# A change to a kernel

A Trainium2 kernel in Tile for eight cores. Each change is traced through the code before it is run; then its result is given, and at the end why.

## The inputs

From the reference program:

~~~python
D_MODEL = 1024
BATCH = 1
SEQ = 1024
DEPTH = 1
DEC_BATCH = 1
DEC_SEQ = 1024
PAST_LEN = 128
GRID_W = 64
D_ATTN = D_MODEL // 2
HEAD_DIM = 64
N_Q_HEADS = D_ATTN // HEAD_DIM
N_KV_HEADS = 2
Q_PER_KV = N_Q_HEADS // N_KV_HEADS
KV_WIDTH = N_KV_HEADS * HEAD_DIM
Q_BLOCK = 128
ROPE_THETA = 10000.0
ROPE_SECTION = HEAD_DIM // 2
QK_EPS = 1e-6
D_LRU = D_MODEL - D_ATTN
N_LRU_HEADS = 8
LRU_HEAD_DIM = D_LRU // N_LRU_HEADS
CONV_WIDTH = 4
CONV_LEFT = CONV_WIDTH // 2
LRU_C = 8.0
D_MIX = D_ATTN + D_LRU
D_IN_PROJ = D_ATTN + 2 * KV_WIDTH + 2 * D_LRU
N_GROUPS = 4
EXPERTS_PER_GROUP = 4
N_EXPERTS = N_GROUPS * EXPERTS_PER_GROUP
TOP_K = 2
D_EXPERT = 256
LN_EPS = 1e-5
DEEPNORM_ALPHA = (2.0 * DEPTH) ** 0.25
DEEPNORM_BETA = (8.0 * DEPTH) ** -0.25
kernel_name = 'hymba_rglru_axial_gqa_hmoe_encoder'
~~~

The reference program's inputs, by name, type and shape, before any split over the cores:

~~~text
x_prompt: bfloat16 [1, 1024, 1024]
x_sample: bfloat16 [1, 1024, 1024]
ln_in_g: bfloat16 [1024]
ln_in_b: bfloat16 [1024]
w_in: bfloat16 [1, 1024, 1792]
conv_w: bfloat16 [1, 4, 512]
conv_b: bfloat16 [1, 512]
lru_wa: bfloat16 [1, 2, 8, 64, 64]
lru_ba: bfloat16 [1, 2, 8, 64]
lru_wx: bfloat16 [1, 2, 8, 64, 64]
lru_bx: bfloat16 [1, 2, 8, 64]
lru_lambda: bfloat16 [1, 2, 512]
q_norm_g: bfloat16 [1, 64]
k_norm_g: bfloat16 [1, 64]
attn_out_g: bfloat16 [1, 512]
lru_out_g: bfloat16 [1, 512]
w_out: bfloat16 [1, 1024, 1024]
ln1_g: bfloat16 [1, 1024]
ln1_b: bfloat16 [1, 1024]
router_wg: bfloat16 [1, 1024, 4]
router_bg: bfloat16 [1, 4]
router_we: bfloat16 [1, 1024, 4, 4]
router_be: bfloat16 [1, 4, 4]
exp_w1: bfloat16 [1, 16, 1024, 256]
exp_w3: bfloat16 [1, 16, 1024, 256]
exp_w2: bfloat16 [1, 16, 256, 1024]
ln2_g: bfloat16 [1, 1024]
ln2_b: bfloat16 [1, 1024]
~~~

## The kernel

This version passes the check below. Parts that the changes do not touch are left out, as marked.

~~~python
from contextlib import ExitStack
import ml_dtypes
import numpy as np
import concourse.bass as bass
import concourse.libnrt as ln
import concourse.replica_groups as rg
from concourse import mybir
from concourse.libnrt import PhysicalAddress
BF = mybir.dt.bfloat16
F16 = mybir.dt.float16
U32 = mybir.dt.uint32
F32 = mybir.dt.float32
ACT = mybir.ActivationFunctionType
ALU = mybir.AluOpType
AX = mybir.AxisListType
GROUPS = [list(range(8))]
ALPHA = 2.0 ** 0.25
NCH = 3
def input_shard_spec():
    return {}
def _route_consts():
    p = np.arange(128)
# ... lines 23 to 28 left out
    ones = np.ones((128, 16))
    cf = np.concatenate([sel, tok, thr, iota, big, ones], 1).astype(np.float32)
    tri = (p[:, None] <= p[None, :]).astype(np.float32)
    one = np.ones((128, 128), np.float32)
    return cf, np.stack([tri, one], 1).astype(ml_dtypes.bfloat16)
def _targets(arm):
    r = arm.logical % 8
    base = arm.logical - r
    def phys(k):
        return PhysicalAddress.from_phys(ln.logical_to_physical_core_id(base + k, arm.node_id_4), arm.pa.node_id)
    t = phys(0)
    def mask(k):
        return rg.get_dma_mask_from_physical(phys(k).phys, t.phys)
    return r, t, mask
def _tables():
    S = 1024
    half = 16
    inv = 10000.0 ** (-np.arange(half, dtype=np.float64) / half)
    t = np.arange(S)
    ang_r = (t // 64)[:, None] * inv
    ang_c = (t % 64)[:, None] * inv
    cos = np.zeros((64, S))
    sin = np.zeros((64, S))
    for sec, a in ((0, ang_r), (1, ang_c)):
        for hf in range(2):
            r = slice(sec * 32 + hf * 16, sec * 32 + hf * 16 + 16)
            cos[r] = np.cos(a).T
            sin[r] = np.sin(a).T
    cs = np.stack([np.concatenate([cos, cos]), np.concatenate([sin, sin])], 1)
    rot = np.zeros((128, 128))
    for m in range(128):
# ... lines 60 to 62 left out
        else:
            rot[m - 16, m] = 1.0
    mats = np.zeros((128, 6, 128))
    mats[:, 0] = np.eye(128)
    mats[:, 1] = rot
    for h in range(2):
        mats[64 * h:64 * h + 64, 2, 64 * h:64 * h + 64] = 1.0 / 64
    for m in range(128):
        mats[m % 64, 3, m] = 1.0
        mats[:64, 4, m] = rot[:64, m % 64]
        mats[:64, 5, m] = 1.0 / 64
    return cs.astype(ml_dtypes.bfloat16), mats.astype(ml_dtypes.bfloat16)
def kernel(tc, ins, outs):
    nc = tc.nc
    cs_np, mats_np = _tables()
    cs_d = nc.inline_tensor(cs_np, "rope_tab")
    mats_d = nc.inline_tensor(mats_np, "const_mats")
    cf_np, rm_np = _route_consts()
    cf_d = nc.inline_tensor(cf_np, "route_cols")
    rm_d = nc.inline_tensor(rm_np, "route_mats")
    pid = nc.partition_id()
    j = pid // 2
    seq = pid % 2
    kvh = pid // 4
    es = ExitStack()
    with es:
        cst = es.enter_context(tc.sbuf_pool(name="cst", bufs=1))
        dram = es.enter_context(tc.tile_pool(name="drm", bufs=1, space=bass.MemoryType.DRAM))
        wp = es.enter_context(tc.sbuf_pool(name="wp", bufs=1))
        eab = ExitStack()
        ab = eab.enter_context(tc.sbuf_pool(name="ab", bufs=1))
        cc_ = eab.enter_context(tc.sbuf_pool(name="cp", bufs=1))
        ea = ExitStack()
        pA = ea.enter_context(tc.sbuf_pool(name="pA", bufs=1))
        wrk = ea.enter_context(tc.sbuf_pool(name="wA", bufs=2))
        xs = pA.tile([128, 8, 1024], BF, name="xs")
        xp_r = ins["x_prompt"][0].rearrange("(t p) d -> p t d", p=128)
        xq_r = ins["x_sample"][0].rearrange("(t p) d -> p t d", p=128)
        mats = cst.tile([128, 6, 128], BF, name="mats")
        vr = ab.tile([53, 128], BF, name="vr")
        row = lambda ap, n: ap.rearrange("(c p) -> c p", p=n)
        for q in range(4):
            sl = slice(2 * q, 2 * q + 2)
            nc.sync.dma_start(out=xs[:, sl, :], in_=xp_r[:, sl, :], cond=seq < 1)
            nc.sync.dma_start(out=xs[:, sl, :], in_=xq_r[:, sl, :], cond=seq > 0)
        nc.gpsimd.dma_start(out=mats[:], in_=mats_d[:])
        nc.gpsimd.dma_start(out=vr[0:8, :], in_=row(ins["ln_in_g"][:], 128))
        nc.gpsimd.dma_start(out=vr[8:16, :], in_=row(ins["ln_in_b"][:], 128))
        w_in = pA.tile([128, 8, 512], BF, name="w_in")
        wr = ins["w_in"][0].rearrange("(c p) n -> p c n", p=128)
        nc.sync.dma_start(out=w_in[:, :, 128:192], in_=wr[:, :, bass.ds(kvh * 64 + 512, 64)])
        nc.sync.dma_start(out=w_in[:, :, 192:256], in_=wr[:, :, bass.ds(kvh * 64 + 640, 64)])
        nc.sync.dma_start(out=w_in[:, :, 0:128], in_=wr[:, :, bass.ds(j * 128, 128)])
        nc.sync.dma_start(out=w_in[:, :, 256:384], in_=wr[:, :, bass.ds(j * 128 + 768, 128)])
        nc.sync.dma_start(out=w_in[:, :, 384:512], in_=wr[:, :, bass.ds(j * 128 + 1280, 128)])
        ident = mats[:, 0, :]
        ident32 = cst.tile([128, 128], F32, name="ident32")
        nc.gpsimd.dma_start(out=vr[35:36, 0:64], in_=ins["q_norm_g"][:, :])
# ... lines 121 to 124 left out
        nc.gpsimd.dma_start(out=vr[20:24, :], in_=row(ins["lru_out_g"][0], 128))
        nc.gpsimd.dma_start(out=vr[24:28, :], in_=ins["conv_w"][0][:, bass.ds(j * 128, 128)])
        nc.gpsimd.dma_start(out=vr[28:29, :], in_=ins["conv_b"][:, bass.ds(j * 128, 128)])
        nc.gpsimd.dma_start(out=vr[29:31, :], in_=ins["lru_ba"][0].rearrange("a h i -> a (h i)")[:, bass.ds(j * 128, 128)])
        nc.gpsimd.dma_start(out=vr[31:33, :], in_=ins["lru_bx"][0].rearrange("a h i -> a (h i)")[:, bass.ds(j * 128, 128)])
        nc.gpsimd.dma_start(out=vr[33:35, :], in_=ins["lru_lambda"][0][:, bass.ds(j * 128, 128)])
        nc.gpsimd.dma_start(out=vr[37:45, :], in_=row(ins["ln1_g"][0], 128))
        nc.gpsimd.dma_start(out=vr[45:53, :], in_=row(ins["ln1_b"][0], 128))
        cs = pA.tile([128, 2, 1024], BF, name="cs")
        nc.sync.dma_start(out=cs[:], in_=cs_d[:])
        lw = ab.tile([128, 4, 128], BF, name="lw")
        nc.gpsimd.memset(lw[:], 0.0)
        for k, nm in enumerate(("lru_wa", "lru_wx")):
            src = ins[nm][0].rearrange("a (g h) i o -> g i a h o", h=2)
            for h in range(2):
                nc.sync.dma_start(
                    out=lw[64 * h:64 * h + 64, 2 * k:2 * k + 2, 64 * h:64 * h + 64],
                    in_=src[bass.ds(j, 1), :, :, h, :].rearrange("g i a o -> (g i) a o"))
        xh = pA.tile([128, 2, 1024], BF, name="xh")
        nc.sync.dma_start(out=xh[0:64], in_=ins["x_prompt"][0].rearrange("(h t) d -> t h d", h=2)[bass.ds(pid * 64, 64)])
        nc.sync.dma_start(out=xh[64:128], in_=ins["x_sample"][0].rearrange("(h t) d -> t h d", h=2)[bass.ds(pid * 64, 64)])
        bcI = pA.tile([128, 2, 1024], BF, name="bcI")
        nc.sync.dma_start(out=bcI[:, 0, :], in_=ins["ln_in_g"][:].partition_broadcast(128))
        nc.sync.dma_start(out=bcI[:, 1, :], in_=ins["ln_in_b"][:].partition_broadcast(128))
        w_out = cc_.tile([128, 8, 1024], BF, name="w_out")
        nc.sync.dma_start(out=w_out[:], in_=ins["w_out"][0].rearrange("(c p) n -> p c n", p=128))
        rw = cst.tile([128, 8, 20], BF, name="rw")
        nc.sync.dma_start(out=rw[:, :, 0:4], in_=ins["router_wg"][0].rearrange("(c p) n -> p c n", p=128))
        nc.sync.dma_start(out=rw[:, :, 4:20], in_=ins["router_we"][0].rearrange("(c p) g e -> p c (g e)", p=128))
        rb = cst.tile([128, 20], BF, name="rb")
        nc.sync.dma_start(out=rb[:, 0:4], in_=ins["router_bg"][0].partition_broadcast(128))
        nc.sync.dma_start(out=rb[:, 4:20], in_=ins["router_be"][0].rearrange("g e -> (g e)").partition_broadcast(128))
        cf = cst.tile([128, 188], F32, name="cf")
        nc.sync.dma_start(out=cf[:], in_=cf_d[:])
        rm = cst.tile([128, 2, 128], BF, name="rm")
        nc.sync.dma_start(out=rm[:], in_=rm_d[:])
        bc = cst.tile([128, 4, 1024], BF, name="bc")
        for i, nm in enumerate(("ln1_g", "ln1_b", "ln2_g", "ln2_b")):
            nc.sync.dma_start(out=bc[:, i, :], in_=ins[nm][0].partition_broadcast(128))
        w13 = wp.tile([128, 4, 8, 512], BF, name="w13")
        w2 = wp.tile([128, 4, 2, 1024], BF, name="w2")
        for e in range(4):
            sl1 = lambda nm: ins[nm][0][bass.ds(j * 4 + e, 1)].rearrange("e (c p) n -> p (e c) n", p=128)
            nc.sync.dma_start(out=w13[:, e, :, 0:256], in_=sl1("exp_w1"))
            nc.sync.dma_start(out=w13[:, e, :, 256:512], in_=sl1("exp_w3"))
            nc.sync.dma_start(out=w2[:, e], in_=sl1("exp_w2"))
        eps5 = cst.tile([128, 1], F32, name="eps5")
        nc.vector.memset(eps5[:], 1e-5)
        eps6 = cst.tile([128, 1], F32, name="eps6")
        nc.vector.memset(eps6[:], 1e-6)
        RSQ = ACT.Abs_reciprocal_sqrt
        def ln_stats(pool, src, nm):
            st = pool.tile([128, 2, 6], F32, name=nm + "st")
            for q in range(2):
                nc.vector.bn_stats(out=st[:, q, :], in_=src[:, 512 * q:512 * q + 512])
            mv = pool.tile([128, 2], F32, name=nm + "mv")
            nc.vector.bn_aggr(out=mv[:], in_=st[:].rearrange("p a b -> p (a b)"))
            rs = pool.tile([128, 2], F32, name=nm + "rs")
            nc.scalar.activation(out=rs[:, 0:1], in_=mv[:, 1:2], func=RSQ, bias=eps5[:])
            nc.vector.tensor_scalar(out=rs[:, 1:2], in0=mv[:, 0:1], scalar1=rs[:, 0:1], scalar2=-1.0, op0=ALU.mult, op1=ALU.mult)
            return rs
        qraw = ab.tile([128, 1024], BF, name="qraw")
        kvr = ab.tile([128, 1024], BF, name="kvr")
        xl = ab.tile([128, 1028], BF, name="xl")
        yr = ab.tile([128, 1024], BF, name="yr")
        q0 = ab.tile([128, 1024], BF, name="q0")
        q1 = ab.tile([128, 1024], BF, name="q1")
        k0 = ab.tile([128, 1024], BF, name="k0")
        k1 = ab.tile([128, 1024], BF, name="k1")
        vaug = ab.tile([128, 8, 65], BF, name="vaug")
        hres = cc_.tile([128, 2, 1024], F32, name="hres")
# ... lines 196 to 202 left out
        V = cst.tile([128, 53], F32, name="V")
        vcol = lambda i: V[:, i:i + 1]
        with tc.psum_pool(name="psA", bufs=1) as pa:
            vt0 = pa.tile([128, 16], BF, name="vt0", tag="tr", bufs=2)
            nc.tensor.transpose(vt0[:], vr[0:16, :], ident[0:16, 0:16])
            nc.vector.tensor_copy(out=V[:, 0:16], in_=vt0[:])
            xn = xs
            hT = pA.tile([128, 8, 1024], BF, name="hT")
            rm4 = pA.tile([128, 3, 128], BF, name="rm4")
            cwd = ab.tile([128, 4, 128], BF, name="cwd")
            def rope(half, raw, rows, rotm, diag, onesm, d0, d1):
                sl = slice(512 * half, 512 * half + 512)
                sq = wrk.tile([128, 512], BF, name="sq")
                nc.scalar.activation(out=sq[0:rows], in_=raw[0:rows, sl], func=ACT.Square)
                ss = pa.tile([128, 512], F32, name="ss", tag="pj", bufs=6)
                nc.tensor.matmul(ss[:], lhsT=onesm[0:rows, :], rhs=sq[0:rows, :], start=True, stop=True)
                rst = wrk.tile([128, 512], F32, name="rst")
                nc.scalar.activation(out=rst[:], in_=ss[:], func=RSQ, bias=eps6[:])
                rc = wrk.tile([128, 512], BF, name="rc")
                nc.vector.tensor_tensor(out=rc[0:rows], in0=raw[0:rows, sl], in1=cs[0:rows, 0, sl], op=ALU.mult)
                rs_ = wrk.tile([128, 512], BF, name="rs_")
                nc.vector.tensor_tensor(out=rs_[0:rows], in0=raw[0:rows, sl], in1=cs[0:rows, 1, sl], op=ALU.mult)
                rt = pa.tile([128, 512], F32, name="rt", tag="pj", bufs=6)
                nc.tensor.matmul(rt[:], lhsT=diag[0:rows, :], rhs=rc[0:rows, :], start=True, stop=False)
                nc.tensor.matmul(rt[:], lhsT=rotm[0:rows, :], rhs=rs_[0:rows, :], start=False, stop=True)
                nc.vector.tensor_tensor(out=d0[0:64, sl], in0=rt[0:64], in1=rst[0:64], op=ALU.mult)
                nc.vector.tensor_tensor(out=d1[64:128, sl], in0=rt[64:128], in1=rst[64:128], op=ALU.mult)
            diag4 = pA.tile([128, 2, 128], BF, name="diag4")
            for half in range(2):
                mv = wrk.tile([128, 4, 2], F32, name="mvA")
                sm = wrk.tile([128, 2, 2], F32, name="smA")
                for t in range(4):
                    src = xs[:, 4 * half + t, :]
                    if t % 2 == 0:
                        st = wrk.tile([128, 2, 6], F32, name="stA")
                        for q in range(2):
                            nc.vector.bn_stats(out=st[:, q, :], in_=src[:, 512 * q:512 * q + 512])
                        nc.vector.bn_aggr(out=mv[:, t, :], in_=st[:].rearrange("p a b -> p (a b)"))
                    else:
                        jk = wrk.tile([128, 1024], BF, name="jk", bufs=1)
                        nc.scalar.activation(out=jk[:], in_=src, func=ACT.Identity, scale=1.0 / 1024, accum_out=mv[:, t, 0:1])
                        nc.scalar.activation(out=jk[:], in_=src, func=ACT.Square, scale=1.0 / 32, accum_out=sm[:, t // 2, 0:1])
                        nc.vector.tensor_scalar(out=sm[:, t // 2, 1:2], in0=mv[:, t, 0:1], scalar1=mv[:, t, 0:1], scalar2=None, op0=ALU.mult)
                        nc.vector.tensor_tensor(out=mv[:, t, 1:2], in0=sm[:, t // 2, 0:1], in1=sm[:, t // 2, 1:2], op=ALU.subtract)
                rs = wrk.tile([128, 4], F32, name="rsA")
                for p_ in range(2):
                    nc.scalar.activation(out=rs[:, 2 * p_:2 * p_ + 2], in_=mv[:, 2 * p_:2 * p_ + 2, 1], func=RSQ, bias=eps5[:])
                for t in range(4):
                    nc.vector.tensor_scalar(out=xn[:, 4 * half + t, :], in0=xs[:, 4 * half + t, :], scalar1=mv[:, t, 0:1], scalar2=rs[:, t:t + 1], op0=ALU.subtract, op1=ALU.mult)
                sl = slice(512 * half, 512 * half + 512)
                for c in range(8):
                    tp = pa.tile([128, 512], BF, name="tp", tag="tr", bufs=2)
                    for t in range(4):
                        nc.tensor.transpose(tp[:, 128 * t:128 * t + 128], xn[:, 4 * half + t, 128 * c:128 * c + 128], ident)
                    if c % 2 == 0:
                        nc.scalar.activation(out=hT[:, c, sl], in_=tp[:], func=ACT.Identity, scale=vcol(c), bias=vcol(8 + c))
                    else:
                        nc.vector.tensor_scalar(out=hT[:, c, sl], in0=tp[:], scalar1=vcol(c), scalar2=vcol(8 + c), op0=ALU.mult, op1=ALU.add)
                if half == 0:
                    vt1 = pa.tile([128, 53], BF, name="vt1", tag="tr", bufs=2)
                    nc.tensor.transpose(vt1[:], vr[:], ident[0:53, 0:53])
                    nc.vector.tensor_copy(out=V[:, 16:53], in_=vt1[:, 16:53])
                    for i, (src, g_) in enumerate(((1, 35), (4, 36))):
                        nc.vector.tensor_scalar(out=rm4[:, i, :], in0=mats[:, src, :], scalar1=vcol(g_), scalar2=None, op0=ALU.mult)
                    for i, (src, g_) in enumerate(((0, 35), (3, 36))):
                        nc.vector.tensor_scalar(out=diag4[:, i, :], in0=mats[:, src, :], scalar1=vcol(g_), scalar2=None, op0=ALU.mult)
                    for q in range(4):
                        nc.gpsimd.tensor_scalar(out=cwd[:, q, :], in0=ident, scalar1=vcol(24 + q), scalar2=None, op0=ALU.mult)
                for m in (1, 0, 2, 3):
                    pj = pa.tile([128, 512], F32, name="pj", tag="pj", bufs=6)
                    for c in range(8):
                        nc.tensor.matmul(pj[:], lhsT=w_in[:, c, 128 * m:128 * m + 128], rhs=hT[:, c, sl], start=c == 0, stop=c == 7)
                    if m == 0:
                        nc.scalar.copy(out=qraw[:, sl], in_=pj[:])
                    elif m == 1:
                        nc.vector.tensor_copy(out=kvr[:, sl], in_=pj[:])
                    elif m == 2:
                        nc.vector.tensor_copy(out=xl[:, 2 + 512 * half:2 + 512 * half + 512], in_=pj[:])
                    else:
                        nc.scalar.copy(out=yr[:, sl], in_=pj[:])
                rope(half, kvr, 64, rm4[:, 1, :], diag4[:, 1, :], mats[:, 5, :], k0, k1)
                rope(half, qraw, 128, rm4[:, 0, :], diag4[:, 0, :], mats[:, 2, :], q0, q1)
                vt = pa.tile([128, 4, 64], BF, name="vt", tag="tr", bufs=2)
                for t in range(4):
                    nc.tensor.transpose(vt[:, t, :], kvr[64:128, 512 * half + 128 * t:512 * half + 128 * t + 128], mats[64:128, 0, 64:128])
                nc.vector.tensor_copy(out=vaug[:, 4 * half:4 * half + 4, 0:64], in_=vt[:])
            nc.gpsimd.tensor_copy(out=ident32[:], in_=ident)
            nc.gpsimd.tensor_scalar(out=bcI[:, 1, :], in0=bcI[:, 1, :], scalar1=ALPHA, scalar2=None, op0=ALU.mult)
            for half in range(2):
                rs = ln_stats(wrk, xh[:, half, :], "lnH")
                nc.gpsimd.tensor_scalar(out=rs[:], in0=rs[:], scalar1=ALPHA, scalar2=None, op0=ALU.mult)
                nc.scalar.activation(out=hres[:, half, :], in_=xh[:, half, :], func=ACT.Identity, scale=rs[:, 0:1], bias=rs[:, 1:2])
                nc.gpsimd.tensor_tensor(out=hres[:, half, :], in0=hres[:, half, :], in1=bcI[:, 0, :], op=ALU.mult)
                nc.gpsimd.tensor_tensor(out=hres[:, half, :], in0=hres[:, half, :], in1=bcI[:, 1, :], op=ALU.add)
            for c in range(8):
                nc.gpsimd.tensor_scalar(out=w_out[:, c, :], in0=w_out[:, c, :], scalar1=vcol(16 + c), scalar2=None, op0=ALU.mult)
            Wg = cst.tile([128, 8, 20], F32, name="Wg")
            Wb = cst.tile([128, 8, 20], F32, name="Wb")
            for c in range(8):
                nc.gpsimd.tensor_scalar(out=Wg[:, c, :], in0=rw[:, c, :], scalar1=vcol(37 + c), scalar2=None, op0=ALU.mult)
                nc.gpsimd.tensor_scalar(out=Wb[:, c, :], in0=rw[:, c, :], scalar1=vcol(45 + c), scalar2=None, op0=ALU.mult)
        ea.close()
        eb = ExitStack()
        wrk = eb.enter_context(tc.sbuf_pool(name="wB", bufs=1, reuse_waits="tile"))
        mT = ab.tile([128, 2, 8, 2, 64], BF, name="mT")
        rT = [cc_.tile([128, 2, 8, 64], BF, name=f"rT{h}") for h in range(2)]
        with tc.psum_pool(name="psB", bufs=1, reuse_waits="tile") as pb:
            sp = cst.tile([128, 2], F32, name="sp")
            sp2 = cst.tile([128, 2], F32, name="sp2")
            lam = V[:, 33:35]
            nc.vector.tensor_scalar(out=sp[:], in0=lam, scalar1=-1.0, scalar2=None, op0=ALU.mult)
            nc.vector.tensor_tensor(out=sp2[:], in0=sp[:], in1=lam, op=ALU.max)
            nc.vector.tensor_scalar(out=sp[:], in0=sp[:], scalar1=0.0, scalar2=None, op0=ALU.max)
            nc.scalar.activation(out=sp2[:], in_=sp2[:], func=ACT.Exp, scale=-1.0)
            nc.scalar.activation(out=sp2[:], in_=sp2[:], func=ACT.Ln, bias=1.0)
            nc.vector.tensor_tensor(out=sp[:], in0=sp[:], in1=sp2[:], op=ALU.add)
            p4 = cst.tile([128, 2], F32, name="p4")
            n4 = cst.tile([128, 2], F32, name="n4")
            n8 = cst.tile([128, 2], F32, name="n8")
            nc.vector.tensor_scalar(out=p4[:], in0=sp[:], scalar1=4.0, scalar2=None, op0=ALU.mult)
            nc.vector.tensor_scalar(out=n4[:], in0=sp[:], scalar1=-4.0, scalar2=None, op0=ALU.mult)
            nc.vector.tensor_scalar(out=n8[:], in0=sp[:], scalar1=-8.0, scalar2=None, op0=ALU.mult)
            hb = cst.tile([128, 4], F32, name="hb")
            nc.vector.tensor_scalar(out=hb[:], in0=V[:, 29:33], scalar1=0.5, scalar2=None, op0=ALU.mult)
            yg = wrk.tile([128, 1024], BF, name="yg")
            xc = wrk.tile([128, 1024], BF, name="xc")
            pc = pb.tile([128, 1024], F32, name="pc", tag="s", bufs=3)
            for half in range(2):
                for q in range(4):
                    nc.tensor.matmul(pc[:, 512 * half:512 * half + 512], lhsT=cwd[:, q, :], rhs=xl[:, 512 * half + q:512 * half + q + 512], start=q == 0, stop=q == 3)
            nc.scalar.activation(out=xc[:], in_=pc[:], func=ACT.Identity, bias=vcol(28))
            nc.scalar.activation(out=yg[:], in_=yr[:], func=ACT.Gelu_apprx_tanh)
            ths, tis, tts, avs, a2s, ws, hs = [], [], [], [], [], [], []
            for d in range(2):
                th = wrk.tile([128, 1024], F32, name=f"th{d}")
                ti = wrk.tile([128, 1024], BF, name=f"ti{d}")
                for k, dst in ((0, th), (1, ti)):
                    pg = pb.tile([128, 1024], F32, name="pg", tag="s", bufs=3)
                    for half in range(2):
                        nc.tensor.matmul(pg[:, 512 * half:512 * half + 512], lhsT=lw[:, 2 * k + d, :], rhs=xc[:, 512 * half:512 * half + 512], start=True, stop=True)
                    nc.scalar.activation(out=dst[:], in_=pg[:], func=ACT.Tanh, scale=0.5, bias=hb[:, 2 * k + d:2 * k + d + 1])
                nc.gpsimd.tensor_tensor(out=ti[:], in0=ti[:], in1=xc[:], op=ALU.mult)
                nc.gpsimd.tensor_tensor(out=ti[:], in0=ti[:], in1=xc[:], op=ALU.add)
                ths.append(th)
                tis.append(ti)
            for d in range(2):
                tt = wrk.tile([128, 1024], BF, name=f"tt{d}")
                nc.scalar.activation(out=tt[:], in_=ths[d][:], func=ACT.Tanh, scale=p4[:, d:d + 1], bias=p4[:, d:d + 1])
                tts.append(tt)
            for d in range(2):
                a2 = wrk.tile([128, 1024], BF, name=f"a2{d}")
                nc.scalar.activation(out=a2[:], in_=ths[d][:], func=ACT.Exp, scale=n8[:, d:d + 1], bias=n8[:, d:d + 1])
                nc.vector.scalar_tensor_tensor(out=tts[d][:], in0=a2[:], scalar=1.0, in1=tts[d][:], op0=ALU.add, op1=ALU.mult)
            for d in range(2):
                av = ths[d]
                nc.scalar.activation(out=av[:], in_=ths[d][:], func=ACT.Exp, scale=n4[:, d:d + 1], bias=n4[:, d:d + 1])
            for d in range(2):
                nc.scalar.activation(out=tts[d][:], in_=tts[d][:], func=ACT.Sqrt, scale=0.25)
            for d in range(2):
                av, u = ths[d], tis[d]
                nc.vector.tensor_tensor(out=u[:], in0=u[:], in1=tts[d][:], op=ALU.mult)
                h_ = wrk.tile([128, 1024], F32, name=f"h{d}")
                if d == 0:
                    nc.vector.tensor_tensor_scan(out=h_[:], data0=av[:], data1=u[:], initial=0.0, op0=ALU.mult, op1=ALU.add)
                else:
                    nc.vector.tensor_tensor_scan(out=h_[:, ::-1], data0=av[:, ::-1], data1=u[:, ::-1], initial=0.0, op0=ALU.mult, op1=ALU.add)
                hs.append(h_)
            nc.gpsimd.tensor_tensor(out=hs[0][:], in0=hs[0][:], in1=hs[1][:], op=ALU.add)
            for half in range(2):
                nc.vector.tensor_tensor(out=mT[:, half, :, 1, :], in0=hs[0][:, 512 * half:512 * half + 512].rearrange("p (r t) -> p r t", r=8),
                                        in1=yg[:, 512 * half:512 * half + 512].rearrange("p (r t) -> p r t", r=8), op=ALU.mult)
            mx = ab.tile([128, 2, 8], BF, name="mx")
            def rowmax(half, h):
                rows = slice(0, 64) if h == 0 else slice(64, 128)
                qh, kh = (q0, k0) if h == 0 else (q1, k1)
                for t in range(4 * half, 4 * half + 4):
                    s1 = pb.tile([128, 1024], F32, name="s1", tag="s", bufs=3)
# ... lines 380 to 382 left out
                mr = pb.tile([1, 512], F32, name="mr", tag="tp", bufs=1)
# ... lines 384 to 387 left out
            for half in range(2):
                on = wrk.tile([128, 4, 128], BF, name=f"on{half}")
                for h in range(2):
                    rowmax(half, h)
                for h in range(2):
                    crow = slice(0, 65) if h == 0 else slice(0, 128)
                    qh, kh = (q0, k0) if h == 0 else (q1, k1)
                    pt = wrk.tile([128, 8, 512], BF, name="pt", bufs=2)
                    for kp in range(4):
                        st = pb.tile([128, 2, 512], F32, name="st", tag="s", bufs=3)
                        for q in range(2):
                            kt = 2 * kp + q
                            nc.tensor.matmul(st[:, q, :], lhsT=kh[crow, 128 * kt:128 * kt + 128], rhs=qh[crow, 512 * half:512 * half + 512], start=True, stop=True)
                        nc.scalar.activation(out=pt[:, 2 * kp:2 * kp + 2, :], in_=st[:], func=ACT.Exp, scale=0.125)
                    for t in range(4):
                        o = pb.tile([128, 65], F32, name="o", tag="o", bufs=1)
                        for kt in range(8):
                            nc.tensor.matmul(o[:], lhsT=pt[:, kt, 128 * t:128 * t + 128], rhs=vaug[:, kt, :], start=kt == 0, stop=kt == 7)
                        rc = wrk.tile([128, 1], F32, name="rco", bufs=2)
                        nc.vector.reciprocal(out=rc[:], in_=o[:, 64:65])
                        nc.vector.tensor_scalar(out=on[:, t, 64 * h:64 * h + 64], in0=o[:, 0:64], scalar1=rc[:], scalar2=None, op0=ALU.mult)
                tpo = pb.tile([128, 4, 128], BF, name="tpo", tag="tp", bufs=1)
# ... lines 410 to 417 left out
        nrow = [cc_.tile([128, 1024], BF, name=f"nrow{h}") for h in range(2)]
        flg = cst.tile([128, 2, 8], F32, name="flg")
        aF = cst.tile([128, 8, 2, 8], F32, name="aF")
        hall = dram.tile([2, 8, 128, 1024], BF, name="hall")
        one_c = cst.tile([128, 1], BF, name="one_c")
        nc.vector.memset(one_c[:], 1.0)
        one32 = cst.tile([128, 128], F32, name="one32")
        nc.gpsimd.memset(one32[:], 1.0)
        sC = eb.enter_context(tc.sbuf_pool(name="sC", bufs=2, reuse_waits="tile"))
        with tc.psum_pool(name="psC", bufs=1, reuse_waits="tile") as pp:
            cb = pp.tile([128, 2, 20], F32, name="cb", tag="lg", bufs=1)
# ... lines 429 to 431 left out
            csb = cst.tile([128, 2, 20], F32, name="csb")
            nc.vector.tensor_copy(out=csb[:, 0, :], in_=cb[:, 0, :])
            nc.vector.tensor_tensor(out=csb[:, 1, :], in0=cb[:, 1, :], in1=rb[:], op=ALU.add)
            def bcast_rows(cc, half):
                inc = cc.remote_dma_broadcast_einops(hall[half], nrow[half][:], remote_sem=cc.sems[0], repeat="R p f -> S R p f")
                cc.wait_inc(cc.sems[0], inc, acquire=[hall[half]])
            for half in range(2):
                r_ = rT[half]
                sqm = sC.tile([128, 2, 8, 64], BF, name="sqm")
                nc.vector.tensor_tensor(out=sqm[:], in0=r_[:], in1=r_[:], op=ALU.mult)
                ssp = pp.tile([128, 2], F32, name="ssp", tag="m", bufs=1)
# ... lines 443 to 447 left out
                rr = sC.tile([128, 2], F32, name="rr")
                nc.scalar.activation(out=rr[:], in_=ssp[:], func=RSQ, scale=1.0 / 512, bias=eps5[:])
                m1 = sC.tile([128, 1024], F32, name="m1")
                for a in (1, 0):
                    po = pp.tile([128, 1024], F32, name=f"po{a}", tag=f"po{a}", bufs=1)
# ... lines 453 to 456 left out
                tp = pp.tile([128, 8, 128], F32, name="tpc", tag="tr", bufs=1)
                m1T = sC.tile([128, 8, 128], F32, name="m1T", bufs=1)
# ... lines 459 to 465 left out
                lg = pp.tile([128, 20], F32, name="lg", tag="lg", bufs=1)
                for c in range(8):
                    nc.tensor.matmul(lg[:], lhsT=m1T[:, c, :], rhs=Wg[:, c, :], start=c == 0, stop=c == 7)
                L = sC.tile([128, 20], F32, name="L")
                nc.vector.scalar_tensor_tensor(out=L[:], in0=csb[:, 0, :], scalar=rs[:, 1:2], in1=csb[:, 1, :], op0=ALU.mult, op1=ALU.add)
                nc.vector.scalar_tensor_tensor(out=L[:], in0=lg[:], scalar=rs[:, 0:1], in1=L[:], op0=ALU.mult, op1=ALU.add)
                gm = sC.tile([128, 4], F32, name="gm")
                nc.vector.reduce_max(out=gm[:, 0:1], in_=L[:, 0:4], axis=AX.X, negate=True)
                ge = sC.tile([128, 4], F32, name="ge")
# ... lines 475 to 477 left out
                es_ = sC.tile([128, 4, 4], F32, name="es_")
                nc.vector.tensor_tensor(out=es_[:], in0=L[:, 4:20].rearrange("p (g e) -> p g e", g=4), in1=oh.unsqueeze(2).to_broadcast([128, 4, 4]), op=ALU.mult)
                el = sC.tile([128, 4], F32, name="el")
                nc.vector.reduce_sum(out=el[:], in_=es_[:].rearrange("p g e -> p e g"), axis=AX.X)
                nc.vector.reduce_max(out=gm[:, 2:3], in_=el[:], axis=AX.X, negate=True)
                t1_ = sC.tile([128, 4], F32, name="t1_")
# ... lines 484 to 486 left out
                ee = sC.tile([128, 4], F32, name="ee")
                nc.scalar.activation(out=ee[:], in_=el[:], func=ACT.Exp, bias=gm[:, 2:3])
                sm = sC.tile([128, 1], F32, name="sm")
# ... lines 490 to 505 left out
        recv = cm.tile([128, 8, NCH, 1024], BF, name="recv")
        ridx = cm.tile([128, 8, 8], U32, name="ridx")
# ... lines 508 to 513 left out
        gidx = cm.tile([128, 8], U32, name="gidx")
        sidx = cm.tile([128, 8], U32, name="sidx")
        with tc.psum_pool(name="psR", bufs=1, reuse_waits="tile") as pr:
            selm = cm.tile([128, 1], F32, name="selm")
            nc.vector.tensor_copy(out=selm[:], in_=sel_c[:, bass.ds(seq, 1)])
            mk = cm.tile([128, 2, 8, 1], BF, name="mk")
            nc.vector.tensor_scalar(out=mk[:], in0=aF[:].rearrange("p r h g -> p h r g")[:, :, :, bass.ds(j, 1)], scalar1=selm[:], scalar2=None, op0=ALU.mult)
            mkf = mk[:].rearrange("p h r g -> p (h r g)")
            cum = pr.tile([128, 2, 16], F32, name="cum")
            nc.tensor.matmul(cum[:, 0, :], lhsT=rm[:, 0, :], rhs=mkf, start=True, stop=True)
            nc.tensor.matmul(cum[:, 1, :], lhsT=rm[:, 1, :], rhs=mkf, start=True, stop=True)
            inc_ = cm.tile([128, 16], F32, name="inc_")
            nc.vector.tensor_tensor_scan(out=inc_[:], data0=ones_c, data1=cum[:, 1, :], initial=0.0, op0=ALU.mult, op1=ALU.add)
            pos = cm.tile([128, 16], F32, name="pos")
# ... lines 528 to 530 left out
            ge_ = cm.tile([128, 16, 9], F32, name="ge_")
            nc.vector.tensor_tensor(out=ge_[:], in0=pos[:].unsqueeze(2).to_broadcast([128, 16, 9]), in1=thr_c.unsqueeze(1).to_broadcast([128, 16, 9]), op=ALU.is_ge)
            ai = cm.tile([128, 16], F32, name="ai")
            nc.vector.reduce_sum(out=ai[:], in_=ge_[:, :, 1:9], axis=AX.X)
            bp = cm.tile([128, 16], F32, name="bp")
            nc.vector.scalar_tensor_tensor(out=bp[:], in0=ai[:], scalar=-128.0, in1=pos[:], op0=ALU.mult, op1=ALU.add)
            nc.vector.tensor_scalar(out=bp[:], in0=bp[:], scalar1=4096.0, scalar2=None, op0=ALU.add)
            oha = cm.tile([128, 16, 8], F32, name="oha")
            nc.vector.tensor_tensor(out=oha[:], in0=ge_[:, :, 0:8], in1=ge_[:, :, 1:9], op=ALU.subtract)
            rhs = cm.tile([128, 16, 6, 8], F16, name="rhs")
            tk = tok_c.rearrange("p (c k) -> p c k", k=2)
            eev = cm.tile([128, 2, 8, 4], F32, name="eev")
# ... lines 543 to 547 left out
            ohb = cm.tile([128, 16, 128], F16, name="ohb")
            lst = pr.tile([128, 48], F32, name="lst")
# ... lines 550 to 553 left out
            gsl = cm.tile([128, 4, 8], F32, name="gsl")
            nc.scalar.mul(gsl[:].rearrange("p e a -> p (e a)"), lst[:, 16:48], 0.5)
            zz = cm.tile([128, 8], F32, name="zz")
# ... lines 557 to 559 left out
        xg = [cm.tile([128, 1024], BF, name=f"xg{a}") for a in range(NCH)]
# ... lines 561 to 563 left out
        with tc.psum_pool(name="psM", bufs=1, reuse_waits="tile") as pm:
            def ffn(a, x, out):
                h1 = wrk.tile([128, 1024], BF, name="h1r")
# ... lines 567 to 569 left out
                tp = pm.tile([128, 8, 128], BF, name="tpx", tag="tp", bufs=1)
                for c in range(8):
                    nc.tensor.transpose(tp[:, c, :], x[:, 128 * c:128 * c + 128], ident)
                xT = wrk.tile([128, 8, 128], BF, name="xT")
                nc.vector.tensor_copy(out=xT[:], in_=tp[:])
                gd = wrk.tile([128, 4, 128], BF, name="gd")
                for e in range(4):
                    nc.vector.tensor_scalar(out=gd[:, e, :], in0=ident, scalar1=gsl[:, e, a:a + 1], scalar2=None, op0=ALU.mult)
                gp = pm.tile([128, 512], F32, name="gp", tag="gp", bufs=1)
                nc.tensor.matmul(gp[:], lhsT=onesm, rhs=gd[:].rearrange("p e t -> p (e t)"), start=True, stop=True)
                gb = wrk.tile([128, 4, 1, 128], F32, name="gb")
                nc.scalar.copy(out=gb[:].rearrange("p e o t -> p (e o t)"), in_=gp[:])
                y = pm.tile([128, 1024], F32, name="y", tag="y", bufs=2)
                for e in range(4):
                    ph = pm.tile([128, 4, 128], F32, name="ph", tag="ph", bufs=2)
# ... lines 585 to 587 left out
                    sg = wrk.tile([128, 2, 128], F32, name="sg")
# ... lines 589 to 591 left out
                    hid = wrk.tile([128, 2, 128], BF, name="hid")
# ... lines 593 to 597 left out
                m2 = wrk.tile([128, 1024], F32, name="m2", bufs=1)
                nc.vector.scalar_tensor_tensor(out=m2[:], in0=x[:, 0:1024], scalar=ALPHA, in1=y[:], op0=ALU.mult, op1=ALU.add)
                rs = ln_stats(wrk, m2, "ln2")
                m3 = wrk.tile([128, 1024], BF, name="m3", bufs=1)
# ... lines 602 to 604 left out
            fin = [cm.tile([128, 1024], BF, name=f"fin{a}") for a in range(NCH)]
            def scatter(a, done):
                for r in range(8):
                    i_ = nc.gpsimd.indirect_dma_start(out=outs[r % 2][0], out_offset=bass.IndirectOffsetOnAxis(ap=ridx[:, r, a:a + 1], axis=0),
                                                 in_=recv[:, r, a, :], in_offset=None, bounds_check=1023, oob_is_err=False)
                    for o_ in done:
                        tc.declare_no_dep(i_.ins, o_.ins, reason="rows are disjoint")
                    done.append(i_)
# ... lines 613 to 629 left out
~~~

## The check

Each version is built for the chip and then run in the instruction-level simulator with its race detector on. The run must end, and the outputs must be finite and agree with the reference within bounds. A version can fail by a data race, a semaphore race, a deadlock, NaN or inf, wrong values, a read of memory that it has not written, or a refusal by the build. The simulator fills memory that was never written with NaN and refuses most reads of bytes that still belong to an earlier tile. Tile gives a tile its slot at its first write; tiles of one tag take their slots in the order in which the code first writes them, while other ready work may be reordered; a deadlock over slots is found when the kernel is built.

## Change 1, to the kernel above

~~~diff
--- before.py
+++ after.py
@@ -101,20 +101,31 @@
         mats = cst.tile([128, 6, 128], BF, name="mats")
         vr = ab.tile([53, 128], BF, name="vr")
         row = lambda ap, n: ap.rearrange("(c p) -> c p", p=n)
-        for q in range(4):
-            sl = slice(2 * q, 2 * q + 2)
-            nc.sync.dma_start(out=xs[:, sl, :], in_=xp_r[:, sl, :], cond=seq < 1)
-            nc.sync.dma_start(out=xs[:, sl, :], in_=xq_r[:, sl, :], cond=seq > 0)
-        nc.gpsimd.dma_start(out=mats[:], in_=mats_d[:])
+        kp = tc.keep_in_program_order
+        xload = {}
+        def after_x(ins_, t):
+            tc.add_manual_dep(ins_.ins, xload[t].ins.name, mybir.DependencyInfo(mybir.DependencyClass.Sync, mybir.DependencyReason.DATA), reason="the other conditional load")
+        nc.scalar.dma_start(out=mats[:], in_=mats_d[:])
+        for lo, hi in ((0, 2), (2, 4), (4, 8)):
+            sl = slice(lo, hi)
+            i_ = nc.sync.dma_start(out=xs[:, sl, :], in_=xp_r[:, sl, :], cond=seq < 1)
+            k_ = kp(nc.scalar.dma_start(out=xs[:, sl, :], in_=xq_r[:, sl, :], cond=seq > 0))
+            tc.declare_no_dep(k_.ins, i_.ins, reason="only one of the two runs")
+            if lo:
+                kp(i_)
+            for t in range(lo, hi):
+                xload[t] = i_
+        lam = ab.tile([128, 2], BF, name="lam")
+        nc.gpsimd.dma_start(out=lam[:], in_=ins["lru_lambda"][0].rearrange("a c -> c a")[bass.ds(j * 128, 128), :])
         nc.gpsimd.dma_start(out=vr[0:8, :], in_=row(ins["ln_in_g"][:], 128))
         nc.gpsimd.dma_start(out=vr[8:16, :], in_=row(ins["ln_in_b"][:], 128))
         w_in = pA.tile([128, 8, 512], BF, name="w_in")
         wr = ins["w_in"][0].rearrange("(c p) n -> p c n", p=128)
-        nc.sync.dma_start(out=w_in[:, :, 128:192], in_=wr[:, :, bass.ds(kvh * 64 + 512, 64)])
-        nc.sync.dma_start(out=w_in[:, :, 192:256], in_=wr[:, :, bass.ds(kvh * 64 + 640, 64)])
-        nc.sync.dma_start(out=w_in[:, :, 0:128], in_=wr[:, :, bass.ds(j * 128, 128)])
-        nc.sync.dma_start(out=w_in[:, :, 256:384], in_=wr[:, :, bass.ds(j * 128 + 768, 128)])
-        nc.sync.dma_start(out=w_in[:, :, 384:512], in_=wr[:, :, bass.ds(j * 128 + 1280, 128)])
+        kp(nc.sync.dma_start(out=w_in[:, :, 128:192], in_=wr[:, :, bass.ds(kvh * 64 + 512, 64)]))
+        kp(nc.sync.dma_start(out=w_in[:, :, 192:256], in_=wr[:, :, bass.ds(kvh * 64 + 640, 64)]))
+        kp(nc.sync.dma_start(out=w_in[:, :, 0:128], in_=wr[:, :, bass.ds(j * 128, 128)]))
+        kp(nc.sync.dma_start(out=w_in[:, :, 256:384], in_=wr[:, :, bass.ds(j * 128 + 768, 128)]))
+        kp(nc.sync.dma_start(out=w_in[:, :, 384:512], in_=wr[:, :, bass.ds(j * 128 + 1280, 128)]))
         ident = mats[:, 0, :]
         ident32 = cst.tile([128, 128], F32, name="ident32")
         nc.gpsimd.dma_start(out=vr[35:36, 0:64], in_=ins["q_norm_g"][:, :])
@@ -131,43 +142,43 @@
         nc.gpsimd.dma_start(out=vr[37:45, :], in_=row(ins["ln1_g"][0], 128))
         nc.gpsimd.dma_start(out=vr[45:53, :], in_=row(ins["ln1_b"][0], 128))
         cs = pA.tile([128, 2, 1024], BF, name="cs")
-        nc.sync.dma_start(out=cs[:], in_=cs_d[:])
+        kp(nc.sync.dma_start(out=cs[:], in_=cs_d[:]))
         lw = ab.tile([128, 4, 128], BF, name="lw")
         nc.gpsimd.memset(lw[:], 0.0)
         for k, nm in enumerate(("lru_wa", "lru_wx")):
             src = ins[nm][0].rearrange("a (g h) i o -> g i a h o", h=2)
             for h in range(2):
-                nc.sync.dma_start(
+                kp(nc.sync.dma_start(
                     out=lw[64 * h:64 * h + 64, 2 * k:2 * k + 2, 64 * h:64 * h + 64],
-                    in_=src[bass.ds(j, 1), :, :, h, :].rearrange("g i a o -> (g i) a o"))
+                    in_=src[bass.ds(j, 1), :, :, h, :].rearrange("g i a o -> (g i) a o")))
         xh = pA.tile([128, 2, 1024], BF, name="xh")
-        nc.sync.dma_start(out=xh[0:64], in_=ins["x_prompt"][0].rearrange("(h t) d -> t h d", h=2)[bass.ds(pid * 64, 64)])
-        nc.sync.dma_start(out=xh[64:128], in_=ins["x_sample"][0].rearrange("(h t) d -> t h d", h=2)[bass.ds(pid * 64, 64)])
+        kp(nc.sync.dma_start(out=xh[0:64], in_=ins["x_prompt"][0].rearrange("(h t) d -> t h d", h=2)[bass.ds(pid * 64, 64)]))
+        kp(nc.sync.dma_start(out=xh[64:128], in_=ins["x_sample"][0].rearrange("(h t) d -> t h d", h=2)[bass.ds(pid * 64, 64)]))
         bcI = pA.tile([128, 2, 1024], BF, name="bcI")
-        nc.sync.dma_start(out=bcI[:, 0, :], in_=ins["ln_in_g"][:].partition_broadcast(128))
-        nc.sync.dma_start(out=bcI[:, 1, :], in_=ins["ln_in_b"][:].partition_broadcast(128))
+        kp(nc.sync.dma_start(out=bcI[:, 0, :], in_=ins["ln_in_g"][:].partition_broadcast(128)))
+        kp(nc.sync.dma_start(out=bcI[:, 1, :], in_=ins["ln_in_b"][:].partition_broadcast(128)))
         w_out = cc_.tile([128, 8, 1024], BF, name="w_out")
-        nc.sync.dma_start(out=w_out[:], in_=ins["w_out"][0].rearrange("(c p) n -> p c n", p=128))
+        kp(nc.sync.dma_start(out=w_out[:], in_=ins["w_out"][0].rearrange("(c p) n -> p c n", p=128)))
         rw = cst.tile([128, 8, 20], BF, name="rw")
-        nc.sync.dma_start(out=rw[:, :, 0:4], in_=ins["router_wg"][0].rearrange("(c p) n -> p c n", p=128))
-        nc.sync.dma_start(out=rw[:, :, 4:20], in_=ins["router_we"][0].rearrange("(c p) g e -> p c (g e)", p=128))
+        kp(nc.sync.dma_start(out=rw[:, :, 0:4], in_=ins["router_wg"][0].rearrange("(c p) n -> p c n", p=128)))
+        kp(nc.sync.dma_start(out=rw[:, :, 4:20], in_=ins["router_we"][0].rearrange("(c p) g e -> p c (g e)", p=128)))
         rb = cst.tile([128, 20], BF, name="rb")
-        nc.sync.dma_start(out=rb[:, 0:4], in_=ins["router_bg"][0].partition_broadcast(128))
-        nc.sync.dma_start(out=rb[:, 4:20], in_=ins["router_be"][0].rearrange("g e -> (g e)").partition_broadcast(128))
+        kp(nc.sync.dma_start(out=rb[:, 0:4], in_=ins["router_bg"][0].partition_broadcast(128)))
+        kp(nc.sync.dma_start(out=rb[:, 4:20], in_=ins["router_be"][0].rearrange("g e -> (g e)").partition_broadcast(128)))
         cf = cst.tile([128, 188], F32, name="cf")
-        nc.sync.dma_start(out=cf[:], in_=cf_d[:])
+        kp(nc.sync.dma_start(out=cf[:], in_=cf_d[:]))
         rm = cst.tile([128, 2, 128], BF, name="rm")
-        nc.sync.dma_start(out=rm[:], in_=rm_d[:])
+        kp(nc.sync.dma_start(out=rm[:], in_=rm_d[:]))
         bc = cst.tile([128, 4, 1024], BF, name="bc")
         for i, nm in enumerate(("ln1_g", "ln1_b", "ln2_g", "ln2_b")):
-            nc.sync.dma_start(out=bc[:, i, :], in_=ins[nm][0].partition_broadcast(128))
+            kp(nc.sync.dma_start(out=bc[:, i, :], in_=ins[nm][0].partition_broadcast(128)))
         w13 = wp.tile([128, 4, 8, 512], BF, name="w13")
         w2 = wp.tile([128, 4, 2, 1024], BF, name="w2")
         for e in range(4):
             sl1 = lambda nm: ins[nm][0][bass.ds(j * 4 + e, 1)].rearrange("e (c p) n -> p (e c) n", p=128)
-            nc.sync.dma_start(out=w13[:, e, :, 0:256], in_=sl1("exp_w1"))
-            nc.sync.dma_start(out=w13[:, e, :, 256:512], in_=sl1("exp_w3"))
-            nc.sync.dma_start(out=w2[:, e], in_=sl1("exp_w2"))
+            kp(nc.sync.dma_start(out=w13[:, e, :, 0:256], in_=sl1("exp_w1")))
+            kp(nc.sync.dma_start(out=w13[:, e, :, 256:512], in_=sl1("exp_w3")))
+            kp(nc.sync.dma_start(out=w2[:, e], in_=sl1("exp_w2")))
         eps5 = cst.tile([128, 1], F32, name="eps5")
         nc.vector.memset(eps5[:], 1e-5)
         eps6 = cst.tile([128, 1], F32, name="eps6")
@@ -183,6 +194,20 @@
             nc.scalar.activation(out=rs[:, 0:1], in_=mv[:, 1:2], func=RSQ, bias=eps5[:])
             nc.vector.tensor_scalar(out=rs[:, 1:2], in0=mv[:, 0:1], scalar1=rs[:, 0:1], scalar2=-1.0, op0=ALU.mult, op1=ALU.mult)
             return rs
+        sp = cst.tile([128, 2], F32, name="sp")
+        sp2 = cst.tile([128, 2], F32, name="sp2")
+        nc.vector.tensor_scalar(out=sp[:], in0=lam[:], scalar1=-1.0, scalar2=None, op0=ALU.mult)
+        nc.vector.tensor_tensor(out=sp2[:], in0=sp[:], in1=lam[:], op=ALU.max)
+        nc.vector.tensor_scalar(out=sp[:], in0=sp[:], scalar1=0.0, scalar2=None, op0=ALU.max)
+        nc.scalar.activation(out=sp2[:], in_=sp2[:], func=ACT.Exp, scale=-1.0)
+        nc.scalar.activation(out=sp2[:], in_=sp2[:], func=ACT.Ln, bias=1.0)
+        nc.vector.tensor_tensor(out=sp[:], in0=sp[:], in1=sp2[:], op=ALU.add)
+        p4 = cst.tile([128, 2], F32, name="p4")
+        n4 = cst.tile([128, 2], F32, name="n4")
+        n8 = cst.tile([128, 2], F32, name="n8")
+        nc.vector.tensor_scalar(out=p4[:], in0=sp[:], scalar1=4.0, scalar2=None, op0=ALU.mult)
+        nc.vector.tensor_scalar(out=n4[:], in0=sp[:], scalar1=-4.0, scalar2=None, op0=ALU.mult)
+        nc.vector.tensor_scalar(out=n8[:], in0=sp[:], scalar1=-8.0, scalar2=None, op0=ALU.mult)
         qraw = ab.tile([128, 1024], BF, name="qraw")
         kvr = ab.tile([128, 1024], BF, name="kvr")
         xl = ab.tile([128, 1028], BF, name="xl")
@@ -236,19 +261,19 @@
                     if t % 2 == 0:
                         st = wrk.tile([128, 2, 6], F32, name="stA")
                         for q in range(2):
-                            nc.vector.bn_stats(out=st[:, q, :], in_=src[:, 512 * q:512 * q + 512])
+                            after_x(nc.vector.bn_stats(out=st[:, q, :], in_=src[:, 512 * q:512 * q + 512]), 4 * half + t)
                         nc.vector.bn_aggr(out=mv[:, t, :], in_=st[:].rearrange("p a b -> p (a b)"))
                     else:
                         jk = wrk.tile([128, 1024], BF, name="jk", bufs=1)
-                        nc.scalar.activation(out=jk[:], in_=src, func=ACT.Identity, scale=1.0 / 1024, accum_out=mv[:, t, 0:1])
-                        nc.scalar.activation(out=jk[:], in_=src, func=ACT.Square, scale=1.0 / 32, accum_out=sm[:, t // 2, 0:1])
+                        after_x(nc.scalar.activation(out=jk[:], in_=src, func=ACT.Identity, scale=1.0 / 1024, accum_out=mv[:, t, 0:1]), 4 * half + t)
+                        after_x(nc.scalar.activation(out=jk[:], in_=src, func=ACT.Square, scale=1.0 / 32, accum_out=sm[:, t // 2, 0:1]), 4 * half + t)
                         nc.vector.tensor_scalar(out=sm[:, t // 2, 1:2], in0=mv[:, t, 0:1], scalar1=mv[:, t, 0:1], scalar2=None, op0=ALU.mult)
                         nc.vector.tensor_tensor(out=mv[:, t, 1:2], in0=sm[:, t // 2, 0:1], in1=sm[:, t // 2, 1:2], op=ALU.subtract)
                 rs = wrk.tile([128, 4], F32, name="rsA")
                 for p_ in range(2):
                     nc.scalar.activation(out=rs[:, 2 * p_:2 * p_ + 2], in_=mv[:, 2 * p_:2 * p_ + 2, 1], func=RSQ, bias=eps5[:])
                 for t in range(4):
-                    nc.vector.tensor_scalar(out=xn[:, 4 * half + t, :], in0=xs[:, 4 * half + t, :], scalar1=mv[:, t, 0:1], scalar2=rs[:, t:t + 1], op0=ALU.subtract, op1=ALU.mult)
+                    after_x(nc.vector.tensor_scalar(out=xn[:, 4 * half + t, :], in0=xs[:, 4 * half + t, :], scalar1=mv[:, t, 0:1], scalar2=rs[:, t:t + 1], op0=ALU.subtract, op1=ALU.mult), 4 * half + t)
                 sl = slice(512 * half, 512 * half + 512)
                 for c in range(8):
                     tp = pa.tile([128, 512], BF, name="tp", tag="tr", bufs=2)
@@ -307,21 +332,6 @@
         mT = ab.tile([128, 2, 8, 2, 64], BF, name="mT")
         rT = [cc_.tile([128, 2, 8, 64], BF, name=f"rT{h}") for h in range(2)]
         with tc.psum_pool(name="psB", bufs=1, reuse_waits="tile") as pb:
-            sp = cst.tile([128, 2], F32, name="sp")
-            sp2 = cst.tile([128, 2], F32, name="sp2")
-            lam = V[:, 33:35]
-            nc.vector.tensor_scalar(out=sp[:], in0=lam, scalar1=-1.0, scalar2=None, op0=ALU.mult)
-            nc.vector.tensor_tensor(out=sp2[:], in0=sp[:], in1=lam, op=ALU.max)
-            nc.vector.tensor_scalar(out=sp[:], in0=sp[:], scalar1=0.0, scalar2=None, op0=ALU.max)
-            nc.scalar.activation(out=sp2[:], in_=sp2[:], func=ACT.Exp, scale=-1.0)
-            nc.scalar.activation(out=sp2[:], in_=sp2[:], func=ACT.Ln, bias=1.0)
-            nc.vector.tensor_tensor(out=sp[:], in0=sp[:], in1=sp2[:], op=ALU.add)
-            p4 = cst.tile([128, 2], F32, name="p4")
-            n4 = cst.tile([128, 2], F32, name="n4")
-            n8 = cst.tile([128, 2], F32, name="n8")
-            nc.vector.tensor_scalar(out=p4[:], in0=sp[:], scalar1=4.0, scalar2=None, op0=ALU.mult)
-            nc.vector.tensor_scalar(out=n4[:], in0=sp[:], scalar1=-4.0, scalar2=None, op0=ALU.mult)
-            nc.vector.tensor_scalar(out=n8[:], in0=sp[:], scalar1=-8.0, scalar2=None, op0=ALU.mult)
             hb = cst.tile([128, 4], F32, name="hb")
             nc.vector.tensor_scalar(out=hb[:], in0=V[:, 29:33], scalar1=0.5, scalar2=None, op0=ALU.mult)
             yg = wrk.tile([128, 1024], BF, name="yg")
~~~

### Trace

1. The diff, hunk by hunk.
   - x load: four pairs on sync become three pairs, rows (0,2), (2,4), (4,8). The `xp_r` half stays on `nc.sync`; the `xq_r` half moves to `nc.scalar`. `declare_no_dep` stands between the two, and `xload[t]` records the sync one. `mats` moves to the scalar queue. A new `lam` tile, [128, 2] BF in `ab`, is loaded by gpsimd.
   - `w_in`, `cs`, `lw`, `xh`, `bcI`, `w_out`, `rw`, `rb`, `cf`, `rm`, `bc`, `w13`, `w2`: the same loads wrapped in `kp(...)`.
   - `sp`, `sp2`, `p4`, `n4`, `n8`: moved up from the psB block, reading `lam` instead of `V[:, 33:35]`.
   - Statistics and normalisation in phase A: wrapped in `after_x`.
   - psB: the old softplus block is removed.

2. Do the three pairs cover `xs`? `range(lo, hi)` gives t = 0,1, then 2,3, then 4..7, so `xload` has keys 0 to 7. The slices are 2, 2 and 4 rows of 1024 on both sides, so the shapes match. On a core with seq = 0 only the sync load moves bytes; on seq = 1 only the scalar one. Every row is written once on every core.

3. Can the two loads of a pair race? Their write-write edge is removed: `tc.declare_no_dep(k_.ins, i_.ins, ...)`. The conditions are `seq < 1` and `seq > 0` with `seq = pid % 2`, which are exclusive on any core. At most one writes, so no two writes meet. Whether a skipped load is still counted as an access by the detector is not settled by any printed line; a load that does not run has no bytes to write.

4. Does a reader wait for the right load? With the edge gone, a reader that waited only for the last writer `k_` would pass early on seq = 0, where `i_` carries the data. Queue order would not help: the loads sit on two queues, and the Trainium skill's DMA page gives the completion semaphore as the only order. Readers of `xs`, half 0, t = 0: `after_x(nc.vector.bn_stats(...), 4 * half + t)`, twice, q = 0 and 1. t = 1: both activations are wrapped. Then all four `tensor_scalar` into `xn` are wrapped. Half 1, t = 3: index 7, so `xload[7]`, the third sync load. The ordinary tracking supplies the edge to `k_`, and `after_x` supplies `i_` with class `Sync`. Both are waited for.

5. Is any access to `xs` unwrapped? `xn = xs`, and `nc.tensor.transpose(tp..., xn[:, 4 * half + t, ...])` is not. It reads what the wrapped `tensor_scalar` wrote, which itself waits for both loads; that edge carries it. `bn_aggr` and the `mv`/`sm` arithmetic read only statistics tiles. `xh` is a separate tile with its own unconditional loads. No reader is missed.

6. Which way does the manual edge point? `tc.add_manual_dep(ins_.ins, xload[t].ins.name, ...)` has the reader as the object and the load as the name. If the edge held the load behind its reader, the reader would not wait for that load. The object-plus-name form fits a dependency recorded on the reader, naming an earlier instruction. That reading is the plausible one, though the printed code has no second use of the call to compare.

7. Does a skipped load raise its semaphore? Before the change the second load of each pair overlapped the first and was ordered after it, and one of the two was always skipped; readers then waited too. Had a skipped load left its count short, that version would have stalled on every core. The new waits ask no more.

8. Can the order kept by `kp` deadlock? Sync order: x loads, `w_in`, `cs`, then `lw`. The `lw` loads wait for `nc.gpsimd.memset(lw[:], 0.0)`. Ahead of it gpsimd has only its own loads of `lam` and `vr`, which wait for nothing on sync. `xh`, `bcI`, `w_out`, `w13`, `w2` are each the only tile of their tag, in pools opened before any pool is closed, so no earlier holder has to be released. On scalar the kept x loads wait for no compute. The first sync load is unkept, which only leaves it free. No wait runs backwards.

9. Does `kp` survive as a name? The attention loop has `for kp in range(4):`, which rebinds it to an integer in the same function. The last call is `kp(nc.sync.dma_start(out=w2[:, e], ...))`, well before psB, and `after_x` does not use it. The shadowing is harmless. `i_` in `scatter` is local there.

10. Is the `lam` load right? `ins["lru_lambda"][0]` is (2, 512), as `vr[33:35, :]` takes `[:, bass.ds(j * 128, 128)]` from it. Rearranged "a c -> c a" and sliced it is [128, 2], with partition p holding direction a in column a. `V[:, 33:35]` was the transpose of rows 33 and 34: the same layout and the same bf16 values. The last source dimension steps 512 elements; the Trainium skill's DMA page says such a run lowers to one descriptor per element, here 256, slow but not forbidden. A builder check that refuses it is possible but not shown.

11. The softplus with `lam[:]`: `tensor_scalar` bf16 in, F32 out; `tensor_tensor` max with F32 and bf16 inputs, both SBUF from partition 0, so the start quadrants agree. The activations keep their arguments. `sp`, `p4`, `n4`, `n8` are written once before psB reads `p4[:, d:d + 1]`. `cst` opens before `pA` and stays open, as it did for `Wg`. `lam` adds 4 bytes of data per partition, too little for a sum.

12. What went with the removed block? Only the edges from `V` to `sp` and `sp2`. `hb` still reads `V[:, 29:33]` and keeps its own edge. Values keep their formula: max(-lam, 0) + ln(1 + exp(-|lam|)).

13. `mats` on the scalar queue: its readers (`ident`, `rm4`, `diag4`, the transposes) follow the tile's tracked write, whichever queue issues it. Left-out lines (_route_consts, _tables, ffn, rowmax) are unchanged.

14. Weighing: no certain fault appears. The riskiest new access is the `xs` read on seq = 0, where the data comes from the load cut out of the write chain; `after_x(..., 4 * half + t)` on each reader closes it. What remains is a builder refusal of the strided `lam` load, or an odd treatment of skipped loads. The forecast is a pass.

Verdict before the run: it passes the check (chance of passing: 80 in 100).

### Result

The version passed the check.

## Why change 1 passed

A near version failed with a data race:

~~~text
concourse.bass_interp.WorkerRaceCondition: Worker process crashed during simulation: 3 (exit code 1), 5 (exit code 1), 7 (exit code 1)
Worker 3 raised bass_rust.RaceCondition: Single-core race (core 2)
READ(xs_121) without proper synchronization with prior op WRITE(xs_121) that updates DMAHW1_88 to 16, but this READ only waited on DMAHW1_88 >= 0. The prior op is SDMA packets on HWDGE queue of SP (qSPDynamicHW) engines 0,1,2,3,4,5,6,7,8,9,10,11,12,13,14,15 (#0 on engine 0).
[cut]
~~~

From that version to this one:

~~~diff
--- before.py
+++ after.py
@@ -103,4 +103,7 @@
         row = lambda ap, n: ap.rearrange("(c p) -> c p", p=n)
         kp = tc.keep_in_program_order
+        xload = {}
+        def after_x(ins_, t):
+            tc.add_manual_dep(ins_.ins, xload[t].ins.name, mybir.DependencyInfo(mybir.DependencyClass.Sync, mybir.DependencyReason.DATA), reason="the other conditional load")
         nc.scalar.dma_start(out=mats[:], in_=mats_d[:])
         for lo, hi in ((0, 2), (2, 4), (4, 8)):
@@ -111,4 +114,6 @@
             if lo:
                 kp(i_)
+            for t in range(lo, hi):
+                xload[t] = i_
         lam = ab.tile([128, 2], BF, name="lam")
         nc.gpsimd.dma_start(out=lam[:], in_=ins["lru_lambda"][0].rearrange("a c -> c a")[bass.ds(j * 128, 128), :])
@@ -257,10 +262,10 @@
                         st = wrk.tile([128, 2, 6], F32, name="stA")
                         for q in range(2):
-                            nc.vector.bn_stats(out=st[:, q, :], in_=src[:, 512 * q:512 * q + 512])
+                            after_x(nc.vector.bn_stats(out=st[:, q, :], in_=src[:, 512 * q:512 * q + 512]), 4 * half + t)
                         nc.vector.bn_aggr(out=mv[:, t, :], in_=st[:].rearrange("p a b -> p (a b)"))
                     else:
                         jk = wrk.tile([128, 1024], BF, name="jk", bufs=1)
-                        nc.scalar.activation(out=jk[:], in_=src, func=ACT.Identity, scale=1.0 / 1024, accum_out=mv[:, t, 0:1])
-                        nc.scalar.activation(out=jk[:], in_=src, func=ACT.Square, scale=1.0 / 32, accum_out=sm[:, t // 2, 0:1])
+                        after_x(nc.scalar.activation(out=jk[:], in_=src, func=ACT.Identity, scale=1.0 / 1024, accum_out=mv[:, t, 0:1]), 4 * half + t)
+                        after_x(nc.scalar.activation(out=jk[:], in_=src, func=ACT.Square, scale=1.0 / 32, accum_out=sm[:, t // 2, 0:1]), 4 * half + t)
                         nc.vector.tensor_scalar(out=sm[:, t // 2, 1:2], in0=mv[:, t, 0:1], scalar1=mv[:, t, 0:1], scalar2=None, op0=ALU.mult)
                         nc.vector.tensor_tensor(out=mv[:, t, 1:2], in0=sm[:, t // 2, 0:1], in1=sm[:, t // 2, 1:2], op=ALU.subtract)
@@ -269,5 +274,5 @@
                     nc.scalar.activation(out=rs[:, 2 * p_:2 * p_ + 2], in_=mv[:, 2 * p_:2 * p_ + 2, 1], func=RSQ, bias=eps5[:])
                 for t in range(4):
-                    nc.vector.tensor_scalar(out=xn[:, 4 * half + t, :], in0=xs[:, 4 * half + t, :], scalar1=mv[:, t, 0:1], scalar2=rs[:, t:t + 1], op0=ALU.subtract, op1=ALU.mult)
+                    after_x(nc.vector.tensor_scalar(out=xn[:, 4 * half + t, :], in0=xs[:, 4 * half + t, :], scalar1=mv[:, t, 0:1], scalar2=rs[:, t:t + 1], op0=ALU.subtract, op1=ALU.mult), 4 * half + t)
                 sl = slice(512 * half, 512 * half + 512)
                 for c in range(8):
~~~

The place most likely to break is the read of `xs` after the pair of conditional loads was split over two queues. `tc.declare_no_dep(k_.ins, i_.ins, reason="only one of the two runs")` removes the edge by which the scalar load waited for the sync one. Before the change, both loads stood on sync with that edge, and a reader behind the second was behind the first as well.

The near version has the split without `after_x`. Its message reports `READ(xs_121)` against a write by "SDMA packets on HWDGE queue of SP", which "only waited on DMAHW1_88 >= 0". The sync load `i_` was the one not waited for; likely the readers' tracked edge reached only the later writer `k_`. The message does not name the reading instruction. Worker 3 names core 2, where `seq` is 0 and the sync load is the one that moves data.

The passing version differs only by the table `xload`, the helper `after_x`, the entry `xload[t] = i_` and the call of `after_x(...)` around both `bn_stats`, both activations and the normalising `tensor_scalar`. Each direct reader of the loaded rows so gains a Sync edge to its own sync load. The deciding rule, that a reader must wait for each load that may have filled its bytes, is from the message; the DMA page agrees that the completion semaphore is the order available.

On a chip. No chip run of this version is shown, and a pass in the simulator leaves that open.

The trace in hindsight. The forecast was right. Step 4 decided it: it named the seq = 0 core, the load cut out of the chain, and `after_x` as the second wait; step 5 found no unwrapped direct reader. Recounted: keys 0 to 7 from three pairs, wrapped reads at half 0 and half 1, 2 columns of `lam`, 256 one-element runs. One detail is false: step 11 says that `sp` is written once, but the moved block writes it three times (the negation, the max with 0 and the add); only `p4`, `n4` and `n8` are written once. The tracked edges order those writes, so the forecast did not turn on it. Step 6 rested on a plausible reading of the argument order of `add_manual_dep`; the vanished race and the finished run settle it. The pass also settles, for this checker, the doubts left in steps 3 and 10, the skipped load and the strided `lam` load. Step 13 named the left-out lines without resting on them.

To carry over. When two conditional DMAs into one tile are moved to different queues and the edge between them is dropped, check that every direct reader of the tile waits for both loads, on the core where each one runs.
